# A change to a kernel

A Trainium2 kernel in raw Bass. Each change is traced through the code before it is run; then its result is given, and at the end why.

## The inputs

From the reference program:

~~~python
D_MODEL = 1024
BATCH = 1
SEQ = 256
DEPTH = 2
HEAD_DIM = 64
BLOCK = 128
A_Q_HEADS = 8
A_KV_HEADS = 2
A_WINDOW = 128
B_Q_HEADS = 8
B_KV_HEADS = 2
CMP_LEN = 32
CMP_STRIDE = 16
CMP_HIDDEN = 128
SLC_LEN = 64
N_SLC = 16
N_LOCAL_SLC = 2
B_WINDOW = 512
D_FF = 2816
CONV_WIDTH = 3
ROPE_THETA = 10000.0
EPS = 1e-6
TINY = 1e-30
A_WIDTH = A_Q_HEADS * HEAD_DIM
A_KV_WIDTH = A_KV_HEADS * HEAD_DIM
B_WIDTH = B_Q_HEADS * HEAD_DIM
B_KV_WIDTH = B_KV_HEADS * HEAD_DIM
N_NSA_GATES = 3 * B_Q_HEADS
IN_SIZES = (A_WIDTH, A_KV_WIDTH, A_KV_WIDTH,
            B_WIDTH, B_KV_WIDTH, B_KV_WIDTH, B_KV_WIDTH, B_KV_WIDTH, B_KV_WIDTH, B_KV_WIDTH,
            N_NSA_GATES, D_MODEL, D_MODEL)
IN_COLS = sum(IN_SIZES)
MIX_WIDTH = D_MODEL
ATTN_HEADS = 8
ATTN_HEAD_DIM = 64
ATTN_DIM = ATTN_HEADS * ATTN_HEAD_DIM
CONV_DIM = D_MODEL // 4
POOL_WINDOWS = (2, 4, 8, 16)
N_POOL_GROUPS = len(POOL_WINDOWS)
POOL_DIM = D_MODEL // 4
POOL_GD = POOL_DIM // N_POOL_GROUPS
Q_BLOCK = 128
def setup_inputs(seed=0):
    out = dict(first_inputs(seed))
    for name, value in second_inputs(seed + 1).items():
        if name != "x":
            out[name + "_2"] = value
    return out
def setup_inputs(seed=0):
    import zlib
    import numpy as np
    out = dict(_drawn_inputs(seed))
    spreads = {}
    factors = {'cmp_b1': 4.194, 'ffn_conv_b': 3.927, 'pool_scale_2': 4.378}
    for name, (base, spread) in spreads.items():
        noise = np.random.default_rng([zlib.crc32(name.encode()), seed]).standard_normal(out[name].shape)
        drawn = base * np.exp(spread * noise) if base else spread * noise
        out[name] = __import__('jax').numpy.asarray(drawn.astype(out[name].dtype))
    for name, factor in factors.items():
        out[name] = (out[name] * factor).astype(out[name].dtype)
    return out
~~~

## The kernel

This version passes the check below. Parts that the changes do not touch are left out, as marked.

~~~python
from contextlib import ExitStack
import numpy as np
import concourse.bass as bass
from concourse import mybir
F32 = mybir.dt.float32
F32R = mybir.dt.float32r
I32 = mybir.dt.int32
ALU = mybir.AluOpType
ACT = mybir.ActivationFunctionType
AX_X = mybir.AxisListType.X
ds = bass.ds
P = 128
S = 256
# ... lines 14 to 18 left out
HD = 64
# ... lines 20 to 22 left out
SCALE = HD ** -0.5
GATE_COL = 2048
GA_COL = GATE_COL + 24
N_CMP = 15
# ... lines 27 to 37 left out
CONST = {"ident": 128, "ntri": 128, "stick": 128, "mask_a": 256, "mask_c": 256,
# ... lines 39 to 44 left out
def host_constants():
# ... lines 46 to 50 left out
    put("ident", np.eye(P))
# ... lines 52 to 70 left out
SKEW = 4
RINGP = 5
class Plan:
# ... lines 74 to 96 left out
    def token_major(self, groups, skew):
        n, c0, base = len(groups), self.chunks, self.passes
        def done(i, th):
            return base + i + 1 + (skew if th and i >= n - skew else 0)
        for i, (_, ks) in enumerate(groups):
            self.size.append(len(ks) * HALF)
            self.loads.append((1, 1))
            self.free.append(("pass", done(i, 1)))
        self.chunks += n
        self.passes += n + skew
        return dict(c=c0, groups=groups, skew=skew, late=n - skew < n // 2, half=(done(n // 2 - 1, 0), done(n // 2 - 1, 1)),
                    last=(done(n - 1, 0), done(n - 1, 1)))
# ... lines 109 to 141 left out
QA, KA, KS, KW, QB, KCB, VCB = 0, 4, 5, 6, 8, 12, 13
PLACE = [QA, QA + 1, QA + 2, QA + 3, KA, KS, KCB, VCB, QB, QB + 1, QB + 2, QB + 3, KW]
# ... lines 144 to 152 left out
UNITS = [(g, qb, hs) for g in range(2) for qb, hs in
         ((0, [4 * g + r for r in range(4)]), (1, [4 * g, 4 * g + 1]), (1, [4 * g + 2, 4 * g + 3]))]
MAPS = [(u, 0) for u in range(6)] + [(u, b) for u in range(6) for b in (1, 2)]
LAST_MAP = list(range(6)) + [7 + 2 * u for u in range(6)]
def build(nc, a, out):
    ctx = ExitStack()
    top = [(nc.sbuf_base + 31) // 32 * 32]
    def sb(name, shape, dt=F32, at=None):
# ... lines 161 to 164 left out
        return nc.alloc_sbuf_tensor_at(name, list(shape), dt, offset=at), at, at + size
# ... lines 166 to 186 left out
    V1 = sb("V1", [P, 3, 2, P])[0]
    w2all = sb("w2all", [P, DEPTH, 2, HD])[0]
    w2cur = sb("w2cur", [P, 2, HD])[0]
# ... lines 190 to 196 left out
    VC = sb("VC", [P, 8, HD], at=cq_at)[0]
# ... lines 198 to 211 left out
    def ws(name, shape, dt=F32):
# ... lines 213 to 216 left out
    QR = ws("QR", [P, 4, S])
    KSW = ws("KSW", [P, 3, S])
    rows_at = w[0]
    PB = ws("PB", [P, RINGP, 512])
# ... lines 221 to 241 left out
    PCT = U1[:, 14, :]
    PC = U1[:, 15, :].rearrange("p (b h c) -> p b h c", b=2, h=8)
    bank = [ctx.enter_context(nc.psum_tensor(f"bank{n}", [P, 512], F32)) for n in range(8)]
# ... lines 245 to 247 left out
    ident = C("ident")
    B1, PSC, CV2 = 0, 4, 8
    def sem(name):
        return ctx.enter_context(nc.semaphore(name))
# ... lines 252 to 254 left out
    x_in, g1_in, g2_in = [sem("x_in0"), sem("x_in1")], sem("g1_in"), sem("g2_in")
# ... lines 256 to 270 left out
    cmp_z, cmp_x, cmp_e, cmp_p = sem("cmp_z"), sem("cmp_x"), sem("cmp_e"), sem("cmp_p")
    cmp_t, cmp_t_out = sem("cmp_t"), sem("cmp_t_out")
    scores_ready, nmax_ready, exp_ready, inv_ready = sem("scores_ready"), sem("nmax_ready"), sem("exp_ready"), sem("inv_ready")
    probs_ready, pt_ready, pt_out, pv_done = sem("probs_ready"), sem("pt_ready"), sem("pt_out"), sem("pv_done")
    o_hi, o_done = sem("o_hi"), sem("o_done")
# ... lines 276 to 290 left out
    def y_bank(th, dh):
        return bank[4 + 2 * th + dh]
# ... lines 293 to 312 left out
    def r_at(n, th, which):
        return th + 1 if n == 0 else 2 + 4 * (n - 1) + (1 if n == LAST else 2) * th + which + 1
    def x_at(n, th, dh):
        return 4 * (n - 1) + 2 * th + dh + 1
    def h_at(n, th, dh):
        return 4 * n + 2 * th + dh + 1
    def gained_at(n, th):
        return 4 * (n - 1) + (2 + 2 * th if STAGES[n - 1]["late"] else 3 + th)
    THREE = [n != 0 for n in range(LAST)]
    EXTRA = [p["up"][2][1] for p in PLAN.one] + [p["in"][2][1] for p in PLAN.one[1:]] + [p[k][2][1] for p in PLAN.two for k in ("in",)] + \
            [p["up"][f][2][1] for p in PLAN.two for f in range(2)]
    EXTRA = {t + m: 4 + m for t in EXTRA for m in range(2)}
    PLACED = {p["early"][3][1] + m: 2 + m for p in PLAN.one for m in range(2)}
    PLACED.update({p["fill"] + m: 4 + m for p in PLAN.one for m in range(2)})
    NARROW = {t + m for L, p in enumerate(PLAN.one) for _, t in p["in"][3 if L else 1:6] + p["early"][:3] for m in range(2)} | \
             {p["in"][6][1] for p in PLAN.one}
    def low_at(t):
        return t + 1 - sum(a <= t for a in NARROW)
    def mix_order(x):
        return [(0, 0), (1, 0), (0, 1), (1, 1)] if x == 0 else [(0, 0), (0, 1), (1, 0), (1, 1)]
    def tile_bank(t):
        return bank[EXTRA[t] if t in EXTRA else PLACED.get(t, t % 4)]
    def gate_place(j):
# ... lines 336 to 345 stand in the diff
            return bank[(0 if i % 2 else 4) + x % 2][:, x // 2 * keys:x // 2 * keys + keys]
        at = (2 * (x // 2) + i % 2) * keys
        return bank[(4 if i // 2 % 2 else 0) + x % 2][:, at:at + keys]
    def score_places(i, x, keys):
        at = 2 * (x // 2) * keys
        return bank[(4 if i // 2 % 2 else 0) + x % 2][:, at:at + 2 * keys]
    def z_bank(h):
        y = PLAN.two[0]["in"][-1][1] % 4
        x = 2 - y
        return bank[(4, 5, x, x + 1, y, y + 1, 5, x)[h]]
    def pooled_place(n):
        return bank[7][:, n * S:n * S + S]
    class Seq:
        def __init__(self, eng, s):
            self.eng, self.s, self.n = eng, s, 0
        def link(self, ins):
            self.n += 1
            ins.then_inc(self.s, 1)
            self.eng.wait_ge(self.s, self.n)
    @block.sync
    def _(sp):
        post = [a[nm][l:l + 1, :] for l in range(DEPTH) for nm in ("attn_post_gain", "ffn_post_gain")]
        post += [a["norm_g_2"][l, g:g + 1, :] for l in range(DEPTH) for g in (1, 3, 5)]
        pre = [a[nm][l:l + 1, :] for l in range(DEPTH) for nm in ("attn_pre_gain", "ffn_pre_gain")]
        pre += [a["norm_g_2"][l, g:g + 1, :] for l in range(DEPTH) for g in (0, 2, 4)]
        def load(c, pieces):
            if c >= RAW:
                sp.wait_ge(wlo_ready, 2 * (c - RAW) + 2)
            for n, (dst, src) in enumerate(pieces):
                sp.dma_start(dst, src).then_inc((landed if n < PLAN.loads[c][0] else rest_landed)[c % RAW], 16)
        def gain_pre(n):
            if n:
                sp.wait_ge(h_ready[0], 2 * n)
                sp.wait_ge(h_ready[1], 2 * n)
            sp.dma_start(G2[:, :], pre[n].broadcast_to([P, D])).then_inc(g2_in, 16)
        def gains(n):
            if n > 1:
                sp.wait_ge(yg_ready, 4 * (n - 1))
            sp.dma_start(G1[:, :], post[n - 1].broadcast_to([P, D])).then_inc(g1_in, 16)
            if n < LAST:
                gain_pre(n)
        def panel(c, w_, c0):
            v = w_[:, c0:c0 + 256].rearrange("(k p) n -> p k n", p=P)
            d = raw[:, c % RAW, :].rearrange("p (k n) -> p k n", n=256)
            load(c, [(d[:, x:x + 4], v[:, x:x + 4]) for x in (0, 4)])
        def two(c, views):
            d = raw[:, c % RAW, :].rearrange("p (m k n) -> p m k n", m=2, n=P)
            load(c, [(d[:, m], v_.rearrange("(k p) n -> p k n", p=P)) for m, v_ in enumerate(views)])
        def value_chunk(w_, c):
            d = raw[:, c % RAW, 0:KD // 2 * VCOLS].rearrange("p (k n) -> p k n", n=VCOLS)
            load(c, [(d[:, :, at:at + n], w_[:, x:x + n].rearrange("(k p) n -> p k n", p=P))
                     for at, x, n in ((0, 640, P), (P, 1664, P), (2 * P, 1920, P + 24))])
        def gate(L, j, c):
            two(c, [a["w_in"][L, :, GA_COL + b * D + j * P:GA_COL + b * D + j * P + P] for b in range(2)])
        def token_major(stage, w_):
            for i, (dh, ks) in enumerate(stage["groups"]):
                c, n = stage["c"] + i, len(ks)
                v = w_[ks[0] * P:(ks[0] + n) * P, half(dh)].rearrange("(k p) n -> p k n", p=P)
                d = raw[:, c % RAW, 0:n * HALF].rearrange("p (k n) -> p k n", n=HALF)
                load(c, [(d[:, x:y], v[:, x:y]) for x, y in ((0, n // 2), (n // 2, n))])
        at = CONST_AT["mask_cmp"][0]
# ... lines 407 to 412 stand in the diff
                w_ = a["w_in"][L]
                if s == 2:
                    d = raw[:, c % RAW, :].rearrange("p (k n) -> p k n", n=256)
                    load(c, [(d[:, :, m * P:m * P + P], w_[:, x:x + P].rearrange("(k p) n -> p k n", p=P))
                             for m, x in enumerate((512, 1536))])
                elif s == 6:
                    for x in range(2):
                        value_chunk(w_[x * HALF:(x + 1) * HALF, :], p["val"] + x)
                    d = raw[:, c % RAW, 0:KD * P].rearrange("p (k n) -> p k n", n=P)
                    v = w_[:, 1792:1920].rearrange("(k p) n -> p k n", p=P)
                    load(c, [(d[:, x:x + 4], v[:, x:x + 4]) for x in (0, 4)])
                else:
                    panel(c, w_, (0, 256, None, 1280, 768, 1024)[s])
                if c == 1:
                    sp.dma_start(posi[:, :], a["positions"][0:1, :].broadcast_to([P, S])).then_inc(consts_in, 16)
                    sp.dma_start(const[:, at:], a["const"][:, at:]).then_inc(consts_in, 16)
                    sp.dma_start(const[:, P:at], a["const"][:, P:at]).then_inc(masks_in, 16)
            for j in range(EARLY):
                gate(L, j, p["early"][j][0])
                if j < 2:
                    c = p["cmp"][j][0]
                    v = a["cmp_w1"][L, j].rearrange("(k p) n -> p k n", p=P)
# ... lines 435 to 451 left out
        for L, p in enumerate(PLAN.two):
# ... lines 453 to 471 left out
        for th in range(2):
            sp.wait_ge(x_ready, x_at(LAST, th, 1))
            sp.dma_start(out[0, th * P:(th + 1) * P, :], X[:, th, :]).then_inc(out_done, 16)
        sp.wait_ge(out_done, 32)
    @block.scalar
    def _(act):
        seq = Seq(act, act_seq)
        cut, squares = [0], [0]
        def f(out_, in_, func, **kw):
            if func == ACT.Copy:
                return nc.scalar.activation(out_, in_, func, **kw)
            kw.setdefault("bias", 0.0)
            kw.setdefault("scale", 1.0)
            return nc.scalar.activation(out_, in_, func, **kw)
        def split_to(c, part=1):
            while cut[0] < min(2 * c + part + 1, 2 * PLAN.chunks):
# ... lines 488 to 495 left out
                if c_ in PLAN.turned:
                    f(neighbours(whi[c_ % RING][:, x:y]), halves(raw[:, c_ % RAW, x:y]), ACT.Copy).then_inc(whi_ready, 1)
                else:
                    f(whi[c_ % RING][:, x:y], raw[:, c_ % RAW, x:y], ACT.Copy).then_inc(whi_ready, 1)
        def low_copy(t, n=S, scale=1.0):
# ... lines 501 to 504 left out
            f(low[:, t % 4, 0:n], tile_bank(t)[:, n:2 * n], ACT.Copy, scale=scale).then_inc(low_ready, 1)
        def whole_copy(t, dst):
# ... lines 507 to 509 left out
            f(dst, tile_bank(t)[:, 0:S], ACT.Copy).then_inc(tile_out, 1)
        def square(src, th, k):
# ... lines 512 to 516 left out
            f(low[:, 2 * junk:2 * junk + 2, :].rearrange("p b t -> p (b t)"), src, ACT.Square,
# ... lines 518 to 527 left out
        def norm(n, next_c):
            for th in range(2):
# ... lines 530 to 542 left out
                f(H[:, th, half(0)], H[:, th, half(0)], ACT.Copy, scale=ns[:, th, 7:8]).then_inc(h_ready[0], 1)
# ... lines 544 to 549 left out
        def high(n, th):
            for dh in range(2):
                act.wait_ge(ht_ready, h_at(n, th, dh))
                hT = y_bank(th, dh)[:, :].rearrange("p (k t) -> p k t", t=P)
                if th and dh == 0:
                    f(hsA[:, 0:2, P:2 * P], hT[:, 0:2, :], ACT.Copy).then_inc(hi_half, 1)
                    f(hsA[:, 2:4, P:2 * P], hT[:, 2:4, :], ACT.Copy).then_inc(hi_ready, 1)
                else:
                    f(hsA[:, 4 * dh:4 * dh + 4, th * P:th * P + P], hT, ACT.Copy).then_inc(hi_ready, 1)
# ... lines 559 to 572 left out
        for th in range(2):
            act.wait_ge(x_in[th], 16)
# ... lines 575 to 587 left out
        for L, p in enumerate(PLAN.one):
            n0, t0, c0 = 2 * L, p["in"][0][1], p["in"][0][0]
            for c in range(13):
# ... lines 591 to 593 left out
                if c in (6, 7):
                    n = c - 6
                    act.wait_ge(cmp_in, 2 * L + n + 1)
                    f(RH[:, n, :, 0:30], PB[:, n, 0:480].rearrange("p (k c) -> p k c", c=30), ACT.Copy).then_inc(cmp_hi, 1)
                if c in (10, 12):
                    t = p["cmp"][c // 2 - 5][1]
                    act.wait_ge(sum_ready, t + 1)
                    f(low[0:4 * N_CMP, t % 4, 0:P], tile_bank(t)[0:4 * N_CMP, P:2 * P], ACT.Copy).then_inc(low_ready, 1)
                elif c == 8:
                    act.wait_ge(value_done, 2 * L + 2)
                    for b in range(2):
                        f(V1[:, :, b, :], bank[4 + b][:, 0:3 * P].rearrange("p (n k) -> p n k", k=P), ACT.Copy).then_inc(value_out, 1)
                    for b in range(2):
                        f(gates[:, b, :], bank[4 + b][:, 3 * P:VCOLS], ACT.Sigmoid).then_inc(gates_ready, 1)
# ... lines 608 to 617 left out
                if c == 4:
                    act.wait_ge(params_ready, 1)
                    for h in range(2):
                        ins = f(w2cur[:, h, :].rearrange("p (j x) -> p j x", x=2), w2all[:, L, 0, :].rearrange("p (x j) -> p j x", x=2), ACT.Copy)
                    ins.then_inc(cur_ready, 1)
                for n, (r, place) in enumerate(KEYS):
                    if rope_step(r) == c - 1:
                        act.wait_ge(rope_done, len(ROPE) * L + r + 1)
                        f(KSW[HD:P, n, :], U1[0:HD, place, :], ACT.Copy)
                        f(KSW[0:HD, n, :], U1[HD:P, place, :], ACT.Copy).then_inc(kswap_done, 1)
                if c in (10, 12):
# ... lines 629 to 631 left out
                    x, b1 = bank[7 - n][:, S:S + 2 * N_CMP], vecT[:, B1 + 2 * L + n:B1 + 2 * L + n + 1]
# ... lines 633 to 642 left out
            act.wait_ge(cmp_kv, L + 1)
            for e in range(2):
                r = slice(HD * e, HD * e + HD)
                ins = f(KC[r, :, N_CMP * e:N_CMP * e + N_CMP], bank[6][r, 0:30].rearrange("p (g c) -> p g c", g=2), ACT.Copy)
            ins.then_inc(cmp_kv_out, 1)
            split_to(p["early"][3][0] + 2)
            done = len(MAPS) * L
            for i in range(len(MAPS) + SKEW + 3):
                m = i - SKEW - 2
                if m == len(MAPS) - 1:
                    low_copy(p["fill"])
                if m in LAST_MAP:
                    o = LAST_MAP.index(m)
                    act.wait_ge(pv_done, done + m + 1)
                    dst, src = o_places(o)
                    f(dst(0), src, ACT.Copy).then_inc(o_hi, 1)
                m = i - SKEW
                if m == len(MAPS) + 1:
                    low_copy(p["fill"] + 1)
                    split_to(p["early"][3][0] + 3)
                if 0 <= m < len(MAPS):
                    act.wait_ge(pt_ready, done + m + 1)
# ... lines 665 to 673 stand in the diff
                    keys = 512 // nh
                    s_ = st[:, i % RINGP]
                    act.wait_ge(nmax_ready, done + i + 1)
                    if br == 0:
                        f(s_[:, 2, 0:nh], s_[:, 2, 0:nh], ACT.Exp)
                    for x in range(nh):
                        p_ = PB[:, i % RINGP, x * keys:(x + 1) * keys]
                        if nh == 4 and br:
                            ins = f(p_, p_, ACT.Exp, bias=s_[:, 0, x:x + 1], scale=-1.0)
                        else:
                            ins = f(p_, p_, ACT.Exp, bias=s_[:, 0, x:x + 1], scale=-1.0, accum_out=s_[:, 1, x:x + 1])
                    ins.then_inc(exp_ready, 1)
                if i in (1, 3):
                    low_copy(fourth + i // 2)
                if i == 2:
                    act.wait_ge(cmp_x, L + 1)
                    f(PC[:, :, :, 0:N_CMP], PC[:, :, :, 0:N_CMP], ACT.Exp, scale=SCALE).then_inc(cmp_e, 1)
                if m == len(MAPS) - 1:
                    split_to(p["early"][3][0] + 3, 0)
            def sigmoids(j):
                g_ = gate_place(j)
                for n in range(2):
# ... lines 696 to 702 left out
            def mixed_hi(x):
                for m in range(2):
                    j = 2 * x + m
                    act.wait_ge(mix_ready, 8 * L + j + 1)
                    f(MS[:, j, 0:S], MX[:, m, :], ACT.Copy).then_inc(mix_hi, 1)
# ... lines 708 to 748 left out
        for L, p in enumerate(PLAN.two):
# ... lines 750 to 765 left out
            if L == 0:
                f(identR[:, :], ident, ACT.Copy)
                for x in range(2):
                    ins = f(stickR[:, x, :], C("stick"), ACT.Copy)
# ... lines 770 to 778 left out
            def heads_hi(s):
                act.wait_ge(stick_pv, 4 * L + s + 1)
                f(hsA[:, s, 0:S], bank[6 + s % 2][:, 0:S], ACT.Copy).then_inc(stick_hi, 1)
            for n, (c, t) in enumerate(p["in"]):
# ... lines 783 to 794 left out
                if n == 4:
                    act.wait_ge(value_done, 2 * DEPTH + 2 * L + 2)
                    for b in range(2):
                        f(V2[:, b, :], bank[6 + b][:, :], ACT.Copy).then_inc(value_out, 1)
# ... lines 799 to 812 left out
    def _(dve):
# ... lines 814 to 816 left out
        def split_to(c, part=1):
            while cut[0] < min(2 * c + part + 1, 2 * PLAN.chunks):
# ... lines 819 to 825 left out
                v.tensor_tensor(lo, w_, hi, ALU.subtract).then_inc(wlo_ready, 1)
        def tile_sum(t, dst, n=S, scale=1.0):
# ... lines 828 to 830 left out
            if scale == 1.0:
                v.tensor_tensor(dst, tile_bank(t)[:, 0:n], low[:, b, 0:n], ALU.add).then_inc(tile_out, 1)
            else:
                v.scalar_tensor_tensor(dst, tile_bank(t)[:, 0:n], scale, low[:, b, 0:n], ALU.mult, ALU.add).then_inc(tile_out, 1)
# ... lines 835 to 871 left out
        def scaled(n, th):
# ... lines 873 to 875 left out
            for dh in range(2) if n == 0 else (1,):
                if n == 0:
                    dve.wait_ge(gain_ready, dh + 1)
                v.scalar_tensor_tensor(H[:, th, half(dh)], X[:, th, half(dh)], ns[:, th, 7:8],
                                       G2[:, half(dh)] if n else bank[6 + dh][:, :], ALU.mult, ALU.mult).then_inc(h_ready[dh], 1)
        def lower(n, th):
            for dh in range(2):
                dve.wait_ge(hi_ready, h_at(n, th, dh))
                hi = hsA[:, 4 * dh:4 * dh + 4, th * P:th * P + P]
                v.tensor_tensor(hsA[:, 4 * dh:4 * dh + 4, S + th * P:S + th * P + P],
                                y_bank(th, dh)[:, :].rearrange("p (k t) -> p k t", t=P), hi.bitcast(F32), ALU.subtract)\
# ... lines 887 to 901 left out
        def turns():
# ... lines 903 to 907 left out
            seq.link(v.tensor_scalar(k, k, ROUND, None, ALU.subtract))
# ... lines 909 to 931 left out
        def parameters():
            dve.wait_ge(rows_t, 1)
            v.tensor_copy(vecT[:, :], bank[5][:, 0:20])
            for k in range(3):
                v.tensor_copy(convT[:, k, :], bank[5][:, (1 + k) * P:(1 + k) * P + 88])
            v.tensor_copy(convT[:, 3, :], bank[4][:, S:S + 88])
            seq.link(v.tensor_copy(posT[:, :], bank[4][:, S + P:S + 2 * P]))
# ... lines 939 to 941 left out
        for L, p in enumerate(PLAN.one):
            n0, t0, c0 = 2 * L, p["in"][0][1], p["in"][0][0]
            def rope(r):
                t, n = ROPE[r][0], len(ROPE[r])
                src = U1[:, PLACE[t]:PLACE[t] + n, :]
                dst = QR[:, t - 8:t - 8 + n, :] if 8 <= t < 12 else src
# ... lines 948 to 950 left out
                seq.link(v.stream_shuffle(tm[:, 0:n, :], src, NEIGHBOUR))
                seq.link(v.tensor_tensor(tm[:, 0:n, :], tm[:, 0:n, :], sinT[:, :].unsqueeze(1).broadcast_to([P, n, S]), ALU.mult))
                dve.wait_ge(cosmul_ready, len(ROPE) * L + r + 1)
                v.tensor_tensor(dst, cq[:, 0:n, :], tm[:, 0:n, :], ALU.add).then_inc(rope_done, 1)
            def cmp_build(n):
                dve.wait_ge(tile_out, t0 + 6 + n + 1)
                dst = PB[:, n, 0:480].rearrange("p (k g c) -> p k g c", g=2, c=N_CMP)
                pos = posT[:, L * 64 + n * 32:L * 64 + n * 32 + 32].rearrange("p (k e) -> p k e", e=2)
                for g in range(2):
                    src = U1[HD * g:HD * g + HD, KCB + n, :].rearrange("p (c l) -> p l c", l=16)
                    for par in range(2):
                        for h in range(2):
                            ins = v.tensor_tensor(
                                dst[HD * par:HD * par + HD, 8 * h:8 * h + 8, g, :],
                                src[:, par:16:2, h:h + N_CMP],
                                pos[HD * g:HD * g + HD, 8 * h:8 * h + 8, par:par + 1].broadcast_to([HD, 8, N_CMP]), ALU.add)
                ins.then_inc(cmp_in, 1)
            def cmp_lo(n):
                dve.wait_ge(cmp_hi, 2 * L + n + 1)
                v.tensor_tensor(RH[:, n, :, 30:60], PB[:, n, 0:480].rearrange("p (k c) -> p k c", c=30),
                                RH[:, n, :, 0:30].bitcast(F32), ALU.subtract).then_inc(cmp_rhs, 1)
# ... lines 972 to 1000 left out
            v.tensor_tensor(VC[:, :, :], bank[6][:, P:P + HD].unsqueeze(1).broadcast_to([P, 8, HD]),
                            C("heads").unsqueeze(2).broadcast_to([P, 8, HD]), ALU.mult).then_inc(cmp_vc, 1)
            rowsP = PC[:, :, :, 0:N_CMP].rearrange("p b h c -> p (b h) c")
            def per_row(k):
                return stc[:, k, :].unsqueeze(2).broadcast_to([P, 16, N_CMP])
            def cmp_scores():
                dve.wait_ge(gates_ready, 2 * L + 2)
                dve.wait_ge(cmp_z, L + 1)
                z = bank[7][:, 0:S].rearrange("p (b h c) -> p b h c", b=2, h=4)
                mask = C("mask_cmp").rearrange("p (b c) -> p b c", b=2)
                for qb in range(2):
                    for par in range(2):
                        ins = v.tensor_tensor(PC[:, qb, par:8:2, 0:N_CMP], z[:, qb, :, N_CMP * par:N_CMP * par + N_CMP],
                                              mask[:, qb:qb + 1, 0:N_CMP].broadcast_to([P, 4, N_CMP]), ALU.add)
# ... lines 1015 to 1017 left out
                v.tensor_tensor(rowsP, rowsP, per_row(0), ALU.subtract).then_inc(cmp_x, 1)
            gate = gates[:, :, :].rearrange("p b (h n) -> p (b h) n", n=3)
            def cmp_normalize():
                dve.wait_ge(cmp_e, L + 1)
                seq.link(v.tensor_reduce(stc[:, 1, :], rowsP, AX_X, ALU.add))
                seq.link(v.tensor_scalar(stc[:, 1, :], stc[:, 1, :], TINY, None, ALU.max))
                seq.link(v.reciprocal(stc[:, 2, :], stc[:, 1, :]))
                seq.link(v.tensor_tensor(stc[:, 3, :], stc[:, 2, :], gate[:, :, 0], ALU.mult))
                v.tensor_tensor(rowsP, rowsP, per_row(3), ALU.mult).then_inc(cmp_p, 1)
            done = len(MAPS) * L
            for i in range(len(MAPS) + SKEW + 3):
                if i < len(MAPS):
                    u, br = MAPS[i]
                    g, qb, hs = UNITS[u]
                    nh = len(hs)
                    keys = 512 // nh
                    s_ = st[:, i % RINGP]
                    m_ = C("mask_c" if br else "mask_a")[:, (1 - qb) * P:2 * P]
                    dve.wait_ge(scores_ready, done + i + 1)
                    if i >= RINGP:
                        dve.wait_ge(pt_ready, done + i - RINGP + 1)
                    for x in range(nh):
                        ins = v.tensor_tensor_reduce(PB[:, i % RINGP, x * keys:(x + 1) * keys], score_place(i, x, keys), m_, -SCALE,
                                                     -3 * NEG if br else nsink[:, L, hs[x]:hs[x] + 1], ALU.add, ALU.min, s_[:, 0, x:x + 1])
                    hd = slice(hs[0], hs[0] + nh)
                    if br == 0:
                        seq.link(ins)
                        ins = v.tensor_tensor(s_[:, 2, 0:nh], s_[:, 0, 0:nh], sink[:, L, hd], ALU.add)
                    ins.then_inc(nmax_ready, 1)
                m = i - 1
                if 0 <= m < len(MAPS):
                    u, br = MAPS[m]
                    g, qb, hs = UNITS[u]
                    nh = len(hs)
                    s_ = st[:, m % RINGP]
                    dve.wait_ge(exp_ready, done + m + 1)
                    if nh == 4 and br:
                        seq.link(v.tensor_reduce(s_[:, 1, :], PB[:, m % RINGP, :].rearrange("p (h k) -> p h k", h=4), AX_X, ALU.add))
                    if br:
                        seq.link(v.tensor_scalar(s_[:, 1, 0:nh], s_[:, 1, 0:nh], TINY, None, ALU.max))
                    else:
                        seq.link(v.tensor_tensor(s_[:, 1, 0:nh], s_[:, 1, 0:nh], s_[:, 2, 0:nh], ALU.add))
                    v.reciprocal(s_[:, 3, 0:nh], s_[:, 1, 0:nh]).then_inc(inv_ready, 1)
                if i < 2:
                    split_to(p["early"][3][0] + 2, i)
                if i in (2, 4):
                    tile_sum(fourth + i // 2 - 1, gate_place(3)[:, i // 2 - 1, :])
                if i == 2:
                    cmp_scores()
                if i == 3:
                    cmp_normalize()
                m = i - SKEW - 2
                if m == len(MAPS) - 1:
                    tile_sum(p["fill"], TA[:, 0, :])
                if m in LAST_MAP:
                    o = LAST_MAP.index(m)
                    dve.wait_ge(o_hi, 12 * L + o + 1)
                    dst, src = o_places(o)
                    v.tensor_tensor(dst(1), src, dst(0).bitcast(F32), ALU.subtract).then_inc(o_done, 1)
            def mixed_lo(x):
                for m in range(2):
                    j = 2 * x + m
                    dve.wait_ge(mix_hi, 8 * L + j + 1)
                    v.tensor_tensor(MS[:, j, S:2 * S], MX[:, m, :], MS[:, j, 0:S].bitcast(F32), ALU.subtract).then_inc(mix_split, 1)
            for n_, (kind, x, c, t) in enumerate(p["branch"]):
                if kind == "gate" and n_ > 1:
                    split_to(c + 3, 0)
                if kind == "gate":
                    if x >= EARLY + 2:
                        dve.wait_ge(mix_ready, 8 * L + x - 1)
                    for n in range(2):
                        tile_sum(t + n, gate_place(x)[:, n, :])
                    split_to(c + 3)
                else:
                    if x:
                        dve.wait_ge(mix_ready, 8 * L + 2 * x)
                    for n, (m, b) in enumerate(mix_order(x)):
                        if x or n:
                            tile_sum(t + n, TA[:, 2 * m + b, :])
                        if n == 1:
                            if x in (1, 2):
                                mixed_lo(x - 1)
                            split_to(c + 3 if x else c + 2)
                    if x == 0:
                        split_to(c + 3)
# ... lines 1103 to 1136 left out
        for L, p in enumerate(PLAN.two):
# ... lines 1138 to 1157 left out
            def heads_lo(s):
                dve.wait_ge(stick_hi, 4 * L + s + 1)
                v.tensor_tensor(hsA[:, s, S:2 * S], bank[6 + s % 2][:, 0:S], hsA[:, s, 0:S].bitcast(F32), ALU.subtract)\
                    .then_inc(stick_done, 1)
            def pooled(n):
# ... lines 1163 to 1165 left out
                v.scalar_tensor_tensor(hsA[:, 6 + n, S:2 * S], pooled_place(n), vecT[:, k:k + 1],
                                       hsA[:, 6 + n, 0:S].bitcast(F32), ALU.mult, ALU.subtract).then_inc(side_done, 1)
# ... lines 1168 to 1198 left out
    def _(pool):
        seq = Seq(pool, pool_seq)
        g_ = nc.gpsimd
        def product(hid0, j, other, t=None):
# ... lines 1203 to 1208 left out
            dst = hid[:, j, :]
            g_.tensor_tensor(HB[:, j % 2, :], x, y, ALU.mult)
            seq.link(g_.tensor_tensor(dst[:, 0:S], x, y, ALU.mult))
            g_.tensor_tensor(dst[:, S:2 * S], HB[:, j % 2, :], dst[:, 0:S].bitcast(F32), ALU.subtract).then_inc(hid_ready, 1)
        def pin(dst, src, s_):
            pool.dma_start(dst, src).then_inc(s_, 16)
# ... lines 1215 to 1222 left out
        for h in range(2):
            pin(rows[:, 5, HD * h:HD * h + HD], a["cmp_pos_emb"].rearrange("l t c d -> (l t c) d"), rows_in)
        pin(w2all[:, :, :, :], a["cmp_w2"].rearrange("l t p d -> p l t d"), params_in)
        for l in range(DEPTH):
            pin(sink[:, l, :], a["attn_sinks"][l:l + 1, :].broadcast_to([P, 8]), params_in)
            for g in range(4):
                r = HD * (g % 2)
                pin(poolw[r:r + HD, l, g // 2, r:r + HD], a["pool_w_2"][l, g], params_in)
# ... lines 1231 to 1233 left out
        for L, p in enumerate(PLAN.one):
# ... lines 1235 to 1239 left out
            g_.memset(PC[:, :, :, N_CMP:], 0.0).then_inc(pad_clear, 1)
# ... lines 1241 to 1249 left out
            for m, (u, br) in enumerate(MAPS):
                g, qb, hs = UNITS[u]
# ... lines 1252 to 1254 left out
                for x in range(nh):
                    p_ = PB[:, m % RINGP, x * keys:(x + 1) * keys]
                    at = 8 * qb + hs[0] + x
                    ins = g_.tensor_scalar(p_, p_, st[:, m % RINGP, 3, x:x + 1], gate[:, at:at + 1, br] if br else 1.0,
                                           ALU.mult, ALU.mult)
                ins.then_inc(probs_ready, 1)
            for j in range(KD):
# ... lines 1262 to 1264 left out
                pool.wait_ge(tile_out, p["mix_tile"][q] + mix_order(q).index((m, 1)) + 1)
# ... lines 1266 to 1273 left out
        for L, p in enumerate(PLAN.two):
# ... lines 1275 to 1283 left out
            for n in range(2):
# ... lines 1285 to 1291 left out
                for hf in range(2):
                    rr = slice(HD * hf, HD * hf + HD)
# ... lines 1294 to 1296 left out
                g_.tensor_tensor(p_, d, p_, ALU.subtract).then_inc(pool_in, 1)
# ... lines 1298 to 1311 left out
            for n in range(2):
                x, y, dst = U2[:, 12 + n, :], U2[:, 14 + n, :], hsA[:, 4 + n, :]
                g_.tensor_tensor(U2[:, 16 + n, :], x, y, ALU.mult)
                seq.link(g_.tensor_tensor(dst[:, 0:S], x, y, ALU.mult))
                g_.tensor_tensor(dst[:, S:2 * S], U2[:, 16 + n, :], dst[:, 0:S].bitcast(F32), ALU.subtract).then_inc(sc_ready, 1)
# ... lines 1317 to 1319 left out
    def _(pe):
        mm = nc.tensor.matmul
# ... lines 1322 to 1324 left out
        def tile(t, c, ks, beside=None, n=S):
# ... lines 1326 to 1329 left out
            for x, (at, rhs) in enumerate(ks):
                def high():
                    if t in NARROW:
                        mm(out_[:, 0:n], whi[slot][:, at:at + P], rhs[:, 0:n], start=x == 0, stop=False, **g32)
                        return mm(out_[:, 0:n], whi[slot][:, at:at + P], rhs[:, n:2 * n], start=False, stop=False, **g32)
                    return mm(out_[:, 0:2 * n], whi[slot][:, at:at + P], rhs[:, 0:2 * n], start=x == 0, stop=False, **g32)
                def lower():
                    if t in NARROW:
                        return mm(out_[:, 0:n], wlo[slot][:, at:at + P], rhs[:, 0:n], start=False, stop=False, **g32)
                    return mm(out_[:, n:2 * n], wlo[slot][:, at:at + P], rhs[:, 0:n], start=False, stop=False, **g32)
# ... lines 1340 to 1358 left out
        def value_product(c, x, cols, banks):
            chunk_here(c)
            for th in range(2):
                out_ = bank[banks[th]][:, 0:cols]
                for j in range(KD // 2):
                    k, at = KD // 2 * x + j, j * cols
                    hi, lo = hsA[:, k, th * P:th * P + P], hsA[:, k, S + th * P:S + th * P + P]
                    mm(out_, hi, whi[c % RING][:, at:at + cols], start=k == 0, stop=False, **g32)
                    mm(out_, lo, whi[c % RING][:, at:at + cols], start=False, stop=False, **g32)
                    ins = mm(out_, hi, wlo[c % RING][:, at:at + cols], start=False, stop=k == KD - 1, **g32)
            ins.then_inc(value_done, 1)
        def transposes(n, th, halves=(0, 1)):
            for dh in halves:
                pe.wait_ge(h_ready[dh], 2 * n + th + 1)
                for x in range(4):
                    k = 4 * dh + x
                    ins = nc.tensor.transpose(y_bank(th, dh)[:, x * P:x * P + P], H[:, th, k * P:k * P + P], ident)
                ins.then_inc(ht_ready, 1)
        def enter(n, chunks, at):
            def both(k, th):
                return hsA[:, k, :].rearrange("p (x t) -> p x t", x=2)[:, :, th * P:th * P + P]
            for c, t in chunks:
                for dh in range(2):
                    pe.wait_ge(whi_ready, 2 * c + 1 + (dh if n == 0 else 1))
                    pe.wait_ge(hs_ready, h_at(n, 0, dh))
                    for m in range(2):
# ... lines 1385 to 1387 left out
                        for k in range(4 * dh, 4 * dh + 4):
                            if n and (c, t) == chunks[-1] and m == 1 and k == KD - 2:
                                transposes(n, 1, (0,))
                            mm(out_, whi[c % RING][:, at(m, k):at(m, k) + P], both(k, 0), start=k == 0, stop=False, **g32)
            if n:
                transposes(n, 1, (1,))
            for j, (c, t) in enumerate(chunks):
                chunk_here(c)
                def upper(m, k):
                    out_ = tile_bank(t + m)[:, :].rearrange("p (x t) -> p x t", x=2)[:, :, P:2 * P]
                    return mm(out_, whi[c % RING][:, at(m, k):at(m, k) + P], both(k, 1), start=False, stop=j == 0 and k == KD - 1, **g32)
                def lower(m, k):
                    return mm(tile_bank(t + m)[:, S:2 * S], wlo[c % RING][:, at(m, k):at(m, k) + P], hsA[:, k, 0:S],
# ... lines 1401 to 1418 left out
        def token_major(n, src, waits=None, insert=None, lead=None):
# ... lines 1420 to 1422 left out
            def products(i, th, ks=None):
# ... lines 1424 to 1426 left out
                for x, k in enumerate(mine):
# ... lines 1428 to 1431 left out
                    hi, lo = src[:, k, th * P:th * P + P], src[:, k, S + th * P:S + th * P + P]
                    mm(y, hi, whi[s][:, x * HALF:x * HALF + HALF], start=k == k_first, stop=False, **g32)
                    mm(y, lo, whi[s][:, x * HALF:x * HALF + HALF], start=False, stop=False, **g32)
                    ins = mm(y, hi, wlo[s][:, x * HALF:x * HALF + HALF], start=False, stop=k == k_end, **g32)
# ... lines 1436 to 1459 left out
        for dh in range(2):
            mm(bank[6 + dh][:, :], ones[:, :], gain0[:, half(dh)], start=True, stop=True, **g32).then_inc(gain_ready, 1)
# ... lines 1462 to 1464 left out
        for L, p in enumerate(PLAN.one):
            n0, t0 = 2 * L, p["in"][0][1]
            def compress(n):
                c, t = p["cmp"][n]
                out_, slot = tile_bank(t), c % RING
                def product(m):
                    def of(x):
# ... lines 1472 to 1478 left out
                        ins = mm(out_[:, 0:2 * P].rearrange("p (x j) -> p x j", x=2), RHP[:, n, at:at + P],
# ... lines 1480 to 1484 left out
            def fold(n):
                pe.wait_ge(tile_out, p["cmp"][n][1] + 1)
                mm(bank[7 - n][:, S:S + 2 * N_CMP], HE[:, n, :], C("fold"), start=True, stop=True, **g32).then_inc(cmp_fold, 1)
# ... lines 1488 to 1492 left out
            for c in range(10):
# ... lines 1494 to 1510 left out
                if c == 2 and L == 0:
                    pe.wait_ge(rows_in, 16 * N_ROWS)
                    for r in range(6):
                        ins = nc.tensor.transpose(bank[5][:, r * P:r * P + P] if r < 4 else bank[4][:, (r - 2) * P:(r - 1) * P],
                                                  rows[:, r, :], ident)
# ... lines 1516 to 1527 left out
            mm(bank[6][:, 0:30], w2cur[:, :, :].rearrange("p r d -> p (r d)"), HC[:, :], start=True, stop=True, **g32)
            mm(bank[6][:, P:P + HD], HCV[:, :, :].rearrange("p h c -> p (h c)"), w2all[:, L, 1, :],
               start=True, stop=True, **g32).then_inc(cmp_kv, 1)
            third, fourth = p["early"][2][1], p["early"][3][1]
            def cmp_scores():
                pe.wait_ge(cmp_kv_out, L + 1)
                for qb in range(2):
                    for j in range(4):
                        at = (4 * qb + j) * 32
                        ins = mm(bank[7][:, at:at + 2 * N_CMP], U1[:, QB + j, qb * P:qb * P + P], KC[:, j // 2, :],
                                 start=True, stop=True, **g32)
                ins.then_inc(cmp_z, 1)
            done = len(MAPS) * L
            def mixed_tile(c, t, m, b):
                chunk_here(c)
                tile(t, c, [((4 * b + k) * 256 + m * P, hsB[:, 4 * b + k, :]) for k in range(4)])
            for i in range(len(MAPS) + SKEW + 1):
                if i < len(MAPS):
                    u, br = MAPS[i]
                    g, qb, hs = UNITS[u]
                    keys = 512 // len(hs)
                    if i == 0:
                        pe.wait_ge(gates_ready, 2 * L + 2)
                        pe.wait_ge(rope_done, len(ROPE) * L + 3)
                        pe.wait_ge(kswap_done, 3 * L + 1)
                    if i == 6:
                        pe.wait_ge(rope_done, len(ROPE) * (L + 1))
                        pe.wait_ge(kswap_done, 3 * L + 3)
                    if i == 1:
# ... lines 1557 to 1562 stand in the diff
                        r = HD * (h % 2)
                        q_ = (QR if br else U1)[r:r + HD, h // 2, qb * P:qb * P + P]
                        if br == 0:
                            k_ = U1[r:r + HD, KA, 0:keys] if h % 2 == g else KSW[r:r + HD, 0, 0:keys]
                            ins = mm(score_place(i, x, keys), q_, k_, start=True, stop=True, **g32)
                        elif br == 1:
                            k_ = U1[r:r + HD, KS:KS + 2, 0:keys] if h % 2 == g else KSW[r:r + HD, 1:3, 0:keys]
                            ins = mm(score_places(i, x, keys).rearrange("p (b k) -> p b k", b=2), q_, k_, start=True, stop=True, **g32)
                    if br < 2:
                        ins.then_inc(scores_ready, 1 + br)
                if i in (1, 3):
                    early_tile(3, i // 2)
                if i == 2:
                    cmp_scores()
                m = i - SKEW
                if 0 <= m < len(MAPS):
                    nh = len(UNITS[MAPS[m][0]][2])
                    nk = 4 // nh
                    pe.wait_ge(probs_ready, done + m + 1)
# ... lines 1582 to 1588 stand in the diff
                        for x in range(nh):
# ... lines 1590 to 1599 stand in the diff
                    u, br = MAPS[m]
                    g, qb, hs = UNITS[u]
                    nh = len(hs)
                    n = nh * P
                    o = m if br == 0 else 6 + u
# ... lines 1605 to 1622 stand in the diff
                m = i - len(MAPS) - SKEW + 1
                if m >= 0:
                    if m == 0:
                        pe.wait_ge(nmax_ready, done + len(MAPS))
                        pe.wait_ge(o_done, 12 * L + 6)
                    mixed_tile(p["branch"][0][2], p["fill"] + m, m, 0)
            pe.wait_ge(o_done, 12 * L + 12)
            for kind, x, c, t in p["branch"]:
                if kind == "gate":
                    two_tiles((c, t), in_pair)
                else:
                    for n, (m, b) in enumerate(mix_order(x)):
                        if x or b:
                            mixed_tile(c, t + n, m, b)
            token_major(n0 + 1, MS, lambda k: (mix_split, 8 * L + k + 1), 2)
            enter(n0 + 1, p["up"][:3], in_pair)
            for ct in p["up"][3:]:
                two_tiles(ct, in_pair)
            token_major(n0 + 2, hid, lambda k: (hid_ready, KF * L + k + 1), 2)
        for L, p in enumerate(PLAN.two):
            n0 = 2 * DEPTH + 3 * L
            def ffn(k, n_):
# ... lines 1645 to 1649 left out
            done = 8 * L
            def logits(s):
                pair = [(z_bank(h), U2[HD * (h % 2):HD * (h % 2) + HD, s, :], U2[HD * (h % 2):HD * (h % 2) + HD, 4 + s, :])
# ... lines 1653 to 1657 left out
                if s == 3:
                    pe.wait_ge(ab_ready, done + 3)
                for b_, q_, k_ in pair:
                    mm(b_[:, 0:S], k_[:, 0:P], q_, start=True, stop=False, **g32)
                for b_, q_, k_ in pair:
                    mm(b_[:, S:S + P], k_[:, P:S], q_[:, P:S], start=False, stop=False, **g32)
                for b_, _, _ in pair:
                    mm(b_[:, :].rearrange("p (x t) -> p x t", x=2)[:, :, 0:P], identR[:, :], stickR[:, :, :],
                       start=False, stop=False, **g32).then_inc(z_ready, 1)
            def sums(h):
                b_, s_ = z_bank(h), SP[:, h % 4, :]
                pe.wait_ge(sp_ready, done + h + 1)
                mm(b_[:, 0:S + P], C("ntri"), s_, start=False, stop=False, **g32)
                mm(b_[:, P:S], nones[:, :], s_[:, S:S + P], start=False, stop=True, **g32).then_inc(cum_ready, 1)
            def values(s):
                b_ = bank[6 + s % 2]
                pe.wait_ge(ab_ready, done + 2 * s + 2)
# ... lines 1675 to 1678 left out
                for e in range(2):
                    h = 2 * s + e
                    mm(b_[HD * e:HD * e + HD, 0:S], V2[:, 0, h * HD:h * HD + HD], AB[:, h % 4, 0:S], start=True, stop=False, **g32)
                for e in range(2):
                    h = 2 * s + e
                    ins = mm(b_[HD * e:HD * e + HD, P:S], V2[:, 1, h * HD:h * HD + HD], AB[:, h % 4, S:S + P],
# ... lines 1685 to 1706 left out
            for n in range(2):
                pe.wait_ge(pool_in, 2 * L + n + 1)
                mm(pooled_place(n), poolw[:, L, n, :], U2[:, 18 + n, :], start=True, stop=True, **g32).then_inc(pool_sum, 1)
# ... lines 1710 to 1748 left out
~~~

## The check

Each version is built for the chip and then run in the instruction-level simulator with its race detector on. The run must end, and the outputs must be finite and agree with the reference within bounds. A version can fail by a data race, a semaphore race, a deadlock, NaN or inf, wrong values, a read of memory that it has not written, or a refusal by the build. The simulator fills memory that was never written with NaN and refuses most reads of bytes that still belong to an earlier tile. The race detector takes semaphore waits and drains, with what follows from them, as order. Queue order serves between TensorE's matmuls and transposes, except in the row-tile case below; on another engine it does not order a compute instruction's write after an earlier compute instruction's read, whatever the distance. It also counts as data races, when nothing orders them, two engines on one PSUM bank and 32-partition quadrant, reads included; two matmuls from different row tiles of one tiling mode into one bank and quadrant; and two Pool instructions in which different Q7 cores both read or both write the same 16 partitions, the cores being counted from each operand's start partition. A wait on an engine's compute instruction covers its earlier compute instructions. Most reads of SBUF or PSUM bytes last written under another tensor's name are refused, padding included.

## Change 1, to the kernel above

~~~diff
--- before.py
+++ after.py
@@ -336,10 +336,12 @@
         if j == 3:
             return tm[:, :, :]
         return SGE[:, 2 * j:2 * j + 2, :] if j < EARLY else SG[:, 2 * (j % 2):2 * (j % 2) + 2, :]
+    def out_place(o):
+        return bank[2 + o % 2][:, o // 2 % 2 * S:o // 2 % 2 * S + S]
     def o_places(o):
         g, qb, hs = UNITS[o % 6]
         j0, nj = 4 * (o // 6) + hs[0] // 2, len(hs) // 2
-        src = bank[2 + o % 2][:, 0:nj * P].rearrange("d (j q) -> d j q", q=P)
+        src = out_place(o)[:, 0:nj * P].rearrange("d (j q) -> d j q", q=P)
         return (lambda part: hsB[:, j0:j0 + nj, part * S + qb * P:part * S + qb * P + P]), src
     def score_place(i, x, keys):
         if i < 6:
@@ -407,6 +409,7 @@
         sp.dma_start(X[:, 0, :], a["x"][0, 0:P, :]).then_inc(x_in[0], 16)
         sp.dma_start(const[:, 0:P], a["const"][:, 0:P]).then_inc(ident_in, 16)
         sp.dma_start(X[:, 1, :], a["x"][0, P:2 * P, :]).then_inc(x_in[1], 16)
+        sp.wait_ge(x_in[0], 16)
         for L, p in enumerate(PLAN.one):
             n = 2 * L
             for s, (c, _) in enumerate(p["in"]):
@@ -665,9 +668,9 @@
                     if m >= 2:
                         act.wait_ge(pv_done, done + m - 1)
                     f(PT[:, m % 2, :], bank[6 + m % 2][:, :], ACT.Copy).then_inc(pt_out, 1)
-                if m == 0:
+                if m == 2:
                     act.wait_ge(cmp_t, L + 1)
-                    f(PCT, bank[7][:, 0:S], ACT.Copy).then_inc(cmp_t_out, 1)
+                    f(PCT, bank[1][:, S:2 * S], ACT.Copy).then_inc(cmp_t_out, 1)
                 if i < len(MAPS):
                     u, br = MAPS[i]
                     nh = len(UNITS[u][2])
@@ -1557,6 +1560,8 @@
                         pe.wait_ge(tile_out, third + 2)
                     if 2 <= i < 6:
                         pe.wait_ge(nmax_ready, done + i - 1)
+                    if i == SKEW + 4:
+                        pe.wait_ge(cmp_t_out, L + 1)
                     if i >= 6 and br == 1:
                         pe.wait_ge(nmax_ready, done + max(i - 2, 5))
                     for x, h in enumerate(hs):
@@ -1582,7 +1587,7 @@
                     if m == 0:
                         pe.wait_ge(cmp_vc, L + 1)
                     elif m == 1:
-                        pe.wait_ge(cmp_t_out, L + 1)
+                        pe.wait_ge(cmp_x, L + 1)
                     else:
                         pe.wait_ge(pt_out, done + m - 1)
                     for kb in range(nk):
@@ -1590,10 +1595,10 @@
                             ins = nc.tensor.transpose(bank[6 + m % 2][:, (kb * nh + x) * P:(kb * nh + x + 1) * P],
                                                       PB[:, m % RINGP, (x * nk + kb) * P:(x * nk + kb + 1) * P], ident)
                     ins.then_inc(pt_ready, 1)
-                if m == 0:
+                if m == 2:
                     pe.wait_ge(cmp_p, L + 1)
                     for qb in range(2):
-                        ins = nc.tensor.transpose(bank[7][:, qb * P:qb * P + P], PC[:, qb, :, :].rearrange("p h c -> p (h c)"), ident)
+                        ins = nc.tensor.transpose(bank[1][:, S + qb * P:S + qb * P + P], PC[:, qb, :, :].rearrange("p h c -> p (h c)"), ident)
                     ins.then_inc(cmp_t, 1)
                 m = i - SKEW - 1
                 if 0 <= m < len(MAPS):
@@ -1605,18 +1610,18 @@
                     pe.wait_ge(pt_out, done + m + 1)
                     if m < 2:
                         pe.wait_ge(tile_out, fourth + 2)
-                    if br < 2 and o >= 2:
-                        pe.wait_ge(o_done, 12 * L + o - 1)
+                    if br < 2 and o >= 4:
+                        pe.wait_ge(o_done, 12 * L + o - 3)
                     def every_other(ap, e):
                         return ap.rearrange("k (j e q) -> k j e q", e=2, q=P)[:, :, e, :]
                     if br == 1:
                         for x, h in enumerate(hs):
                             j, r = x // 2 * P, HD * (x % 2)
-                            mm(bank[2 + o % 2][r:r + HD, j:j + P], VC[:, h, :], PCT[:, qb * P:qb * P + P],
+                            mm(out_place(o)[r:r + HD, j:j + P], VC[:, h, :], PCT[:, qb * P:qb * P + P],
                                start=j == 0, stop=False, **g32)
                     for kb in range(qb + 1):
                         for e in range(2):
-                            ins = mm(bank[2 + o % 2][HD * e:HD * e + HD, 0:n // 2], V1[:, br, kb, HD * g:HD * g + HD],
+                            ins = mm(out_place(o)[HD * e:HD * e + HD, 0:n // 2], V1[:, br, kb, HD * g:HD * g + HD],
                                      every_other(PT[:, m % 2, kb * n:kb * n + n], e),
                                      start=br == 0 and kb == 0, stop=br != 1 and kb == qb, **g32)
                     ins.then_inc(pv_done, 1)
~~~

### Trace

1. The hunks, in order.
- `out_place(o)` is new: `bank[2 + o % 2]`, columns `o // 2 % 2 * S` to `+S`. `o_places` takes `src` from it.
- SP: `sp.wait_ge(x_in[0], 16)` is added after the second X load.
- ACT: the PCT copy moves from `m == 0` to `m == 2`; its source becomes `bank[1][:, S:2 * S]`.
- PE: `pe.wait_ge(cmp_t_out, L + 1)` is added at `i == SKEW + 4`, that is i = 8.
- PE: at `m == 1` the wait on `cmp_t_out` becomes a wait on `cmp_x`.
- PE: the PC transposes move to `m == 2` (i = 6) and to `bank[1]` columns 256..511.
- PE: the wait before the PV matmuls goes from `o >= 2: o_done, 12L + o - 1` to `o >= 4: o_done, 12L + o - 3`; the PV and VC matmuls write `out_place(o)`.

2. `out_place` with numbers, S = 256. o=0: bank 2, columns 0..255. o=1: bank 3, 0..255. o=2: bank 2, 256..511. o=3: bank 3, 256..511. o=4: bank 2, 0..255 again. The widest use is `0:n // 2` with n = 4·128, so 256 columns, which fits the half. The columns of o and o+2 are disjoint, but the bank is the same and both cover all 128 partitions (`HD * e:HD * e + HD`, e = 0, 1).

3. The schedule of output o for the first six maps, where m = o and L = 0.
- PE: `m = i - SKEW - 1`, so the PV matmuls of o issue at i = o + 5 and increment `pv_done` to o + 1.
- ACT: `m = i - SKEW - 2`, so at i = o + 6 it waits `pv_done >= o + 1`, copies `src` into `dst(0)`, and `o_hi` becomes o + 1.
- DVE: at the end of its trip i = o + 6 it waits `o_hi >= o + 1`, then `v.tensor_tensor(dst(1), src, dst(0).bitcast(F32), ALU.subtract).then_inc(o_done, 1)` reads the PSUM bank; `o_done` becomes o + 1.
The old wait for o=2 was `o_done >= 1`: DVE had finished with bank 2 before PE wrote it again. The new code has no wait for o=2 and o=3, and for o=4 only `o_done >= 1`, which covers o=0 and not o=2.

4. Does another wait order DVE's read of o=0 (bank 2, DVE trip 6) before the PV matmuls of o=2 (bank 2, PE trip 7)? The PE waits up to that point:
- Scores at i = 7: `MAPS[7] = (0, 2)`, br = 2, so `if i >= 6 and br == 1` is false. At i = 6 the wait was `nmax_ready >= max(4, 5) = 5`, incremented at the top of DVE trip 4.
- Transposes, m = 3: `probs_ready >= 4`. Pool's waits are left out (lines 1252 to 1254). The data it reads, `st[:, m % RINGP, 3, ...]`, comes from the `reciprocal` of map 3, DVE trip 4. Also `pt_out >= 2`, from ACT trip 5.
- PV, m = 2: `pt_out >= 3`, the ACT copy of `PT[:, 0, :]` at ACT trip 6 (m = i − 4 = 2).
That last increment follows, in ACT order, the ACT copy of o=0 at the top of trip 6, so ACT's read of bank 2 is covered. What ACT has waited for by then: `nmax_ready >= 6` in trip 5 (top of DVE trip 5), `pv_done >= 1`, `pt_ready >= 3`. Nothing there reaches DVE trip 6. The DVE read of o=0 sits at the end of DVE trip 6, signalled only by `o_done = 1` or later DVE increments such as `nmax_ready = 8`, and PE has waited for neither.

5. The other direction: is DVE's read of o=0 ordered after the PV of o=2? DVE trip 6 waits `scores_ready >= 7` (PE trip 6), `pt_ready >= 2`, `exp_ready >= 6` (ACT trip 5), `o_hi >= 1` (ACT trip 6, after `pv_done >= 1`). `split_to` and `tile_sum` run only at i < 2 and i in (2, 4). `pv_done = 3` is not among these. The TensorE write to bank 2 columns 256..511 and the VectorE read of bank 2 columns 0..255 are therefore unordered, on all four quadrants. The Trainium skill, PSUM — Partial Sum Buffer, states that two engines on one bank and quadrant collide even at disjoint columns, and that PSUM is to be guarded by bank and quadrant, not by address. The check counts this pair as a data race. The pattern repeats for o=3 against o=1 in bank 3, and for o=4 against o=2.

6. Written bits. For br = 0, `start=True` at kb = 0 clears the bits of the whole bank; the other half holds a finished sum that is only read, and the data stay. For o ≥ 6 the group runs over maps 6+2u and 7+2u, and the next group, o+1, is in the other bank, so no open group loses its bits.

7. PC transposes in bank 1. `score_place` for odd i < 6 uses `bank[0 + x % 2]`. Map 5 is unit 5, nh = 2, keys = 256: x = 1 writes bank 1, columns 0..255, and DVE reads it in trip 5, ending in `nmax_ready = 6`. PE at i = 6 transposes into bank 1 after `nmax_ready >= 5`, `probs_ready >= 3` (data from DVE trip 3), `pt_out >= 1` and `cmp_p` (DVE trip 3). `pt_out = 1` is ACT trip 4, which has seen `nmax_ready >= 4` only. The DVE read of map 5's scores is thus not ordered before the transposes: a second bank conflict, bank 1, met at PE trip 6, one trip before that of step 5.

8. Later use of bank 1. Map 6: `i // 2 % 2 = 1`, banks 4 and 5. Map 8: banks 0 and 1, all 512 columns; the new `cmp_t_out >= L + 1` at i = 8 covers ACT's copy out of bank 1. ACT's own read at trip 6 follows its `nmax_ready >= 6` wait of trip 5, so ACT and DVE do not meet there. PCT is first read at m = 6, i = 11, after the i = 8 wait. ACT's copy needs `cmp_t` from PE trip 6, whose waits are all met from trips ≤ 5 of the other engines, so no cycle forms.

9. Bank 7 at m = 1. The transposes overwrite the z scores that DVE's `cmp_scores` reads; `cmp_x` is incremented by the last DVE instruction of that function, so `cmp_x >= L + 1` covers the reads.

10. `x_in[0]` receives one increment of 16 in the printed lines, from a DMA already issued; the SP wait is met and only delays the weight loads.

11. Weighing. No deadlock and no illegal operand appear. Unordered PSUM bank pairs between TensorE and VectorE appear in the first layer, among them bank 1 at PE trip 6 (step 7) and bank 2 at PE trip 7 (steps 4 and 5), the latter through the removal of the `o_done` wait that had closed it. Both lack a semaphore chain on every schedule. The forecast is a data race by PSUM bank conflict.

Verdict before the run: it fails with a data race (chance of passing: 3 in 100).

### Result

The version failed with a data race.

~~~text
PsumBankConflict: PSUM bank conflict (core 0): PE WRITE(bank1) and the earlier DVE READ(bank1) both use PSUM bank 1, partitions 0-31, and nothing orders them: the earlier instruction is DVE instruction #165 and engine PE is only synchronized with DVE instructions through #162.
Prior Instruction I-5334 : DVE TENSOR_TENSOR_REDUCE_ADD_MIN out=[dt.float32@PB_93_set+256:[[2560, 128], [1, 256]], dt.float32@st_76_set+1:[[80, 128], [1, 1]]] in=[dt.float32@bank1_set:[[512, 128], [1, 256]], dt.float32@const_63_set+384:[[1002, 128], [1, 256]], dt.float32@nsink_73_set+7:[[16, 128], [1, 1]], -0.125] isa_opcode=174 verify=True op_name=TENSOR_TENSOR_REDUCE_ADD_MIN rd1_en=True subdim=0 shape=CustomDveShape.TTSS imm2=0.0 row=1 perf_max=0 stateful=False 
Current Instruction I-10762 :  PE Matmult wait:S[cmp_p]>=1 out=[dt.float32@bank1_set+256:[[512, 128], [1, 128]]] in=[dt.float32@const_63_set:[[1002, 128], [1, 128]], dt.float32@U1_90_set+3840:[[4096, 128], [1, 128]]] start_tensor_calc=True stop_tensor_calc=True is_transpose=True tile_size=(128, 128) tile_position=(0, 0) 
~~~

## Trying a fix

Step 7 found it: I-10762, the PC transpose, meets DVE #165, map 5's bank1 read; PE is synchronized through #162. PE needs `nmax_ready >= done + 6` there. Steps 4 and 5 show the same slip in banks 2 and 3, so the loosened `o_done` wait must return.

~~~diff
--- before.py
+++ after.py
@@ -1597,4 +1597,5 @@
                     ins.then_inc(pt_ready, 1)
                 if m == 2:
+                    pe.wait_ge(nmax_ready, done + 6)
                     pe.wait_ge(cmp_p, L + 1)
                     for qb in range(2):
@@ -1611,6 +1612,6 @@
                     if m < 2:
                         pe.wait_ge(tile_out, fourth + 2)
-                    if br < 2 and o >= 4:
-                        pe.wait_ge(o_done, 12 * L + o - 3)
+                    if br < 2 and o >= 2:
+                        pe.wait_ge(o_done, 12 * L + o - 1)
                     def every_other(ap, e):
                         return ap.rearrange("k (j e q) -> k j e q", e=2, q=P)[:, :, e, :]
~~~

The sixth `nmax_ready` increment follows DVE's map 5 reads, so bank 1 is free before the transposes. DVE trip 5 needs only PE trips up to 5, so no cycle forms. The restored `o_done` wait covers both readers of the previous output in its bank. The moved halves and later PCT copy remain. The risk is a conflict resting on left-out waits, such as those guarding PC or PCT; the printed order makes passing likely. Chance of passing: 90 in 100.

The patched version passed the check.

The pass confirms the patch under the check; it was not run on a chip. It cures the reported bank 1 fault, and it also orders the bank 2 and 3 pairs. The `nmax_ready` wait adds only the missing order. The restored `o_done` wait gives up the overlap that the halves were meant to allow: `out_place` stays, but its alternating columns then serve no purpose. No run tested either hunk alone, and no message showed the bank 2 and 3 conflict.

## Why change 1 failed

The rule is in the Trainium skill, PSUM — Partial Sum Buffer: TensorE and VectorE may not use one bank and quadrant at once, even at disjoint columns.

In the original kernel the PC transposes went to bank 7 behind `cmp_p`, and bank 1 was next written by map 8, behind `nmax_ready >= 6`.

On a chip, an overlap in time would raise `PSUM_COLLISION` and could corrupt the scores read.

The trace in hindsight. Step 7 decided it, with the pair, the missing increment and its place one trip before the bank 2 conflict.

Step 5 is false in "`split_to` and `tile_sum` run only at i < 2 and i in (2, 4)": `tile_sum(p["fill"], ...)` also runs at i = 17 + 6 = 23, which leaves trip 6 unaffected.

Steps 4 and 7 omitted PE's `tile_out, fourth + 2` wait, which reaches the end of DVE trip 4 and closes neither pair. Both steps rested on Pool's left-out waits; the message confirms that these do not cover the bank 1 read. Step 5 also gives the write of o=2 as columns 256..511. Unit 2 has two heads, so `n // 2` is 128 and the write covers columns 256..383; the bank is the same, so the conflict stands. No printed wait orders the bank 2 pair of steps 4 and 5, but the message does not reach it and Pool's waits are left out, so that conflict is likely and not shown.

To carry over. When a TensorE output moves into unused columns of a PSUM bank, list every other engine's access to that bank and quadrant, and check that a chain of semaphore waits orders each of them against the new write, before or after it. Disjoint columns give no protection.
